# A change to a kernel

A Trainium2 kernel in raw Bass. Each change is traced through the code before it is run; then its result is given, and at the end why.

## The inputs

From the reference program:

~~~python
D_MODEL = 1024
BATCH = 1
SEQ = 256
DEPTH = 1
CHUNK = 64
SG_BLOCK = 128
A_WIDTH = 1024
A_GROUPS = 8
A_GROUP_DIM = A_WIDTH // A_GROUPS
B_WIDTH = 1024
B_GROUPS = 8
CONV_WIDTH = 3
D_FF = 4 * D_MODEL
N_BRANCHES = 2
EPS = 1e-6
IN_COLS = 2 * A_WIDTH + 3 * B_WIDTH + N_BRANCHES * D_MODEL
DEPTH_2 = 2
Q_BLOCK = 128
ROPE_THETA = 500000.0
NORM_EPS = 1e-6
N_MIXERS = 2
DA_HEADS = 8
DA_HEAD_DIM = D_MODEL // (2 * DA_HEADS)
DA_ROT = DA_HEAD_DIM // 4
MLA_HEADS = 16
MLA_Q_RANK = 384
MLA_KV_RANK = 256
MLA_NOPE = 64
MLA_ROPE = 32
MLA_V = 64
FFN_HIDDEN = 2816
N_DA_LAYERS = (DEPTH_2 + N_MIXERS - 1) // N_MIXERS
N_MLA_LAYERS = DEPTH_2 // N_MIXERS
_drawn_inputs = setup_inputs
def setup_inputs(seed=0):
    out = dict(first_inputs(seed))
    for name, value in second_inputs(seed + 1).items():
        if name != "x":
            out[name + "_2"] = value
    return out
def setup_inputs(seed=0):
    import zlib
    import numpy as np
    out = dict(_drawn_inputs(seed))
    spreads = {}
    factors = {'b_gate': 8.0,
     'attn_norm_g_2': 5.714,
     'ffn_norm_g_2': 7.228,
     'da_lam_q1_2': 8.0,
     'da_lam_k1_2': 3.233,
     'da_lam_q2_2': 2.768,
     'da_subln_g_2': 7.923,
     'mla_q_norm_g_2': 25.026,
     'mla_kv_norm_g_2': 30.852,
     'ffn_conv_b_2': 6.789,
     'final_norm_g_2': 32.211}
    for name, (base, spread) in spreads.items():
        noise = np.random.default_rng([zlib.crc32(name.encode()), seed]).standard_normal(out[name].shape)
        drawn = base * np.exp(spread * noise) if base else spread * noise
        out[name] = __import__('jax').numpy.asarray(drawn.astype(out[name].dtype))
    for name, factor in factors.items():
        out[name] = (out[name] * factor).astype(out[name].dtype)
    return out
~~~

## The kernel

This version passes the check below. Parts that the changes do not touch are left out, as marked.

~~~python
from contextlib import ExitStack
import concourse.bass as bass
from concourse import mybir
import numpy as np
ALU = mybir.AluOpType
ACT = mybir.ActivationFunctionType
AX = mybir.AxisListType
F32 = mybir.dt.float32
F32R = mybir.dt.float32r
P = 128
SEQ = 256
TT = SEQ // P
# ... lines 13 to 21 left out
DA_HEADS, DA_DIM = 8, 64
DA_ROT = DA_DIM // 4
LAMBDA_INIT = 0.2
MLA_HEADS, NOPE, ROPE, MLA_V = 16, 64, 32, 64
Q_RANK, KV_RANK = 384, 256
HEAD = NOPE + ROPE
THETA = 500000.0
RING = 4
RAW = 2
LEAD = 2
SLOT = 2048
PAIR = 2 * P
# ... lines 34 to 54 left out
N_UKV = N_MLA + 3
N_UQ = N_UKV + 2
N_WO2 = N_UQ + 8
N_FFN1 = N_WO2 + 4
N_END = N_FFN1 + 2 * FB
PLAIN = [n for n in range(N_END) if n < N_FF or N_MLA <= n < N_UKV or N_UQ <= n < N_FFN1]
def bank_of(n):
    return n % 2 if N_UQ <= n < N_WO2 else n % RING
def uses(n, bank=None):
    bank = bank_of(n) if bank is None else bank
    return sum(1 for m in PLAIN if m < n and bank_of(m) == bank)
# ... lines 66 to 71 left out
def chunk_words(n):
    n0 = gated_stage(n)
    if n0 is not None:
        return D if is_down(n - n0) else KT * PAIR
    if n == N_MLA:
        return KT * (Q_RANK + KV_RANK + ROPE - 2 * PAIR)
    if N_UQ <= n < N_WO2:
        return Q_RANK // P * PAIR
    return SLOT
def gated_stage(n):
    return next((n0 for n0 in (N_FFN0, N_FFN1) if n0 <= n < n0 + 2 * FB), None)
def raw_slot(n):
    n0 = gated_stage(n)
    return n % RAW if n0 is None else n % RAW + RAW * ((n - n0) % 4 // 2)
def loads(n):
    n0 = gated_stage(n)
    if N_UQ <= n < N_WO2:
# ... lines 89 to 128 left out
MIX, FF, QKV, FFN0, MLA, FFN1, FINAL = range(7)
# ... lines 130 to 148 left out
def build(nc, a, out):
    ctx = ExitStack()
    with ctx:
# ... lines 152 to 160 left out
        lat = sb("lat", [P, 5, 2, SEQ], F32R)
        zT = lat[:, 0:4, :, :].rearrange("p (a b) h s -> p a b h s", a=2)
# ... lines 163 to 168 left out
        ones = {w: sb(f"ones_{w}", [P, P]) for w in (D, Q_RANK, KV_RANK)}
# ... lines 170 to 187 left out
        scaled = sb("scaled", [P, SEQ])
# ... lines 189 to 211 left out
        q_sb = sb("q_sb", [P, MLA_HEADS, SEQ], F32, base_two)
# ... lines 213 to 221 left out
        raw_more = q_sb[:].rearrange("p (s a) b -> p s (a b)", s=RAW)
# ... lines 223 to 226 left out
        psum = ctx.enter_context(nc.psum_tensor("psum", [P, 8, 2, SEQ], F32))
        ups, up = psum[:, 0:2], [psum[:, 0], psum[:, 1]]
        bank = [psum[:, 2], psum[:, 3], psum[:, 6], psum[:, 7]]
        py, px = psum[:, 4], psum[:, 5]
# ... lines 231 to 235 left out
        bank_free = [sem(f"bank_free{b}") for b in range(RING)]
# ... lines 237 to 286 left out
        K0 = DA_HEADS
        def rows_bank(step, t):
            return up[t] if step == 0 else bank[ROWS_BANK[step][t]]
        def da_out_bank(c):
            return (bank[1], bank[3], up[0], up[1])[c]
        def out_bank(p):
            return bank[0] if p == 7 else bank[3]
# ... lines 294 to 305 left out
        def _(sp):
# ... lines 307 to 314 left out
            def load(n, src, i=0):
                _, kts, cols = src.shape
                dst = landing(n)[:, 0:kts * cols].rearrange("p (t c) -> p t c", c=cols)
# ... lines 318 to 320 left out
            def slot_free(n, i=0):
                if not isinstance(i, int):
                    sp.wait_ge(lo_ready, i * RING + (n - (RAW if gated_stage(n) is None else 2 * RAW) + 1))
                elif raw_before(n) is not None:
# ... lines 325 to 350 left out
            for name, rows in VEC_ROWS[1:]:
# ... lines 352 to 354 left out
                elif len(v.shape) == 2:
# ... lines 356 to 358 left out
                sp.dma_start(vec_rows[COL[name]:COL[name] + rows, 0, :], src).then_inc(vec_landed, 16)
# ... lines 360 to 424 left out
            for l, n0 in ((0, N_FFN0), (1, N_FFN1)):
                if l == 1:
# ... lines 427 to 431 left out
                    for c in range(8):
                        load_uq(N_UQ + c, w_uq[:, :, c * 2 * HEAD:(c + 1) * 2 * HEAD])
                    load_square(N_WO2, w_o2)
# ... lines 435 to 447 left out
        def _(pe):
            mm = nc.tensor.matmul
            def weight(n, part, cols, kt, c0, m):
                return whl[:, n % RING, part, kt * cols + c0:kt * cols + c0 + m]
# ... lines 452 to 463 left out
            def take(n, i=0):
                pe.wait_ge(lo_ready, i * RING + (n + 1))
                if not (isinstance(i, int) and uses(n) + i == 0):
                    pe.wait_ge(bank_free[bank_of(n)], i + uses(n))
                return bank[bank_of(n)]
            def project(n, src, i=0, cols=PAIR, blocks=((0, P), (P, P)), kts=KT, first=None, half=None):
                b = take(n, i) if half in (None, 0) else bank[bank_of(n)]
                order = [(j, kt) for j in range(len(blocks)) for kt in range(kts) if half in (None, j)]
                if first is not None:
                    order.sort(key=lambda at: at[1])
                for j, kt in order:
                    if first is not None and j == 0:
                        first(kt)
                    c0, m = blocks[j]
                    last = columns(b[0:m, j, :], n, cols, kt, c0, m, hi_lo(src, kt),
                                   j == 0 and kt == 0, kt == kts - 1)
                if half in (None, 1):
                    last.then_inc(chunk_used, 1)
            def project_tokens(n, src, first=None, half=None):
                b = take(n) if half in (None, 0) and n >= N_MIX else bank[bank_of(n)]
# ... lines 484 to 506 left out
            def turn_reciprocal(half, bank):
                for t in range(TT):
                    last = nc.tensor.transpose(bank[:, 1, t * P:(t + 1) * P], rstd[:, half, t * P:(t + 1) * P], ident)
# ... lines 510 to 512 left out
            nc.tensor.transpose(bank[3][:, 0, 0:KT], vec_rows[0:KT, 0, :], ident[0:KT, 0:KT]).then_inc(mix_turned, 1)
# ... lines 514 to 524 left out
            turn_x(bank, vtok, 0, None)
            pe.wait_ge(xn_ready, 2)
            turn_x(bank, vtok, 1, xn_turned)
# ... lines 528 to 531 left out
            def v_rows(n):
                order = [(t, at) for t in range(TT) for at in range(KT // 2)]
                for t, at in order:
# ... lines 535 to 541 left out
                    w_hi, w_lo = [weight(n, part, 2 * PAIR, at, 0, 2 * PAIR) for part in range(2)]
                    last = tokens(flat(bank[n // 2 * 2 + t]), n, w_hi, w_lo, hi_lo(hT, kt), t, kt == 0, kt == KT - 1)
# ... lines 544 to 548 left out
            def turn_vectors():
# ... lines 550 to 552 left out
                for v, rows in enumerate(VEC_TILES):
                    last = nc.tensor.transpose(pyf[:, VEC_AT[v]:VEC_AT[v] + rows], vec_rows[0:rows, v, :],
                                               ident[0:rows, 0:rows])
# ... lines 556 to 563 left out
            def mixer(i, spatial=False):
                for s in range(4):
# ... lines 566 to 571 left out
                    project(N_MIX + s, hT, i)
# ... lines 573 to 585 left out
            with pe.Fori(0, 4) as i:
                project(N_GATE, hT, i)
                pe.wait_ge(a_ready, 4)
                project(N_GATE + 1, aT, i)
                project(N_GATE + 2, hT, i)
                pe.wait_ge(c_ready, 4)
                project(N_GATE + 3, cT, i)
# ... lines 593 to 595 left out
            def project_square(n0, src, first):
                for c in range(4):
                    project(n0 + c, src, first=first if c == 0 else None)
            def ffn(l, n0, units, kts, k):
# ... lines 600 to 619 left out
                def token_sum(t, half):
                    return bank[2 * t + half].rearrange("p a b -> p (a b)")
                def down_tokens(j, m, q, i=0):
# ... lines 623 to 627 left out
                    for t in range(TT):
                        for half in range(2):
                            w_hi, w_lo = [weight(n, part, D, 0, half * D // 2, D // 2) for part in range(2)]
# ... lines 631 to 634 left out
                def down_unit(j, m, q, i=0):
# ... lines 636 to 642 left out
                    for blk in range(KT):
                        for kt in range(kts):
                            z = zT[:, q, kt + late_z(l, j, units), :, :]
                            last = columns(bank[blk // 2][:, blk % 2, :], n, D, kt, blk * P, P,
                                           (z[:, 0, :], z[:, 1, :]),
                                           begin and kt == 0 and blk % 2 == 0, end and kt == kts - 1)
# ... lines 649 to 678 left out
            def mean_rows():
                pe.wait_ge(ss_ready, sum(SUMS[:QKV]) + 1)
# ... lines 681 to 684 left out
            def rows(step, h, ts=range(TT), ats=range(KT // 2), by_tile=False):
                n = N_DA + 2 * step + h
                order = [(t, at) for t in ts for at in ats]
                if by_tile:
                    order.sort(key=lambda o: o[1])
                for t, at in order:
                    kt = h * (KT // 2) + at
                    if t == 0 and at == 0:
                        pe.wait_ge(lo_ready, n + 1)
                    if kt == 0 and step >= 2:
                        pe.wait_ge(rows_read, 2 * step + t - 2)
                    if step == 0 and t == 0:
                        pe.wait_ge(h_ready, KT * QKV + kt + 1)
                    if step == 0 and t == 1 and kt == 0:
                        pe.wait_ge(ffs[0]["up_read"], FF_UNITS)
                    w_hi, w_lo = [weight(n, part, 2 * PAIR, at, 0, 2 * PAIR) for part in range(2)]
                    last = tokens(flat(rows_bank(step, t)), n, w_hi, w_lo, hi_lo(hT, kt), t, kt == 0, kt == KT - 1)
                    if t == 0 and kt == KT - 1:
                        last.then_inc(rows_first, 1)
                    if t == TT - 1 and at == KT // 2 - 1:
                        last.then_inc(chunk_used, 1)
            def turn_rows(x, t):
# ... lines 707 to 709 left out
                for i in range(4):
                    last = nc.tensor.transpose(flat(bank[3])[:, i * P:(i + 1) * P], qk_rows[x % 2][:, t, i * P:(i + 1) * P],
# ... lines 712 to 732 left out
            def da_scores(h):
# ... lines 734 to 736 left out
                part = [slice(c * DA_DIM, (c + 1) * DA_DIM) for c in range(2)]
                scores(up, [q_sb[r, h, :] for r in part], [k_sb[r, K0 + h, :] for r in part])
            def da_turn(h):
                if h == 0:
                    pe.wait_ge(std_ready, sum(SUMS[:QKV + 1]))
# ... lines 742 to 756 left out
            def wo(c, kts):
                n = N_WO + 2 * (kts[0] // 4) + c // 2
                pe.wait_ge(lo_ready, n + 1)
                if kts[0] == 0:
                    pe.wait_ge(*((rows_read, 11), (rows_read, 12), (om_ready, 2), (om_ready, 2))[c])
                for kt in kts:
                    pe.wait_ge(om_ready, kt // 2 + 1)
                    for blk in range(2):
                        last = columns(bank[WO_BANK[c]][:, blk, :], n, 2 * PAIR, kt % 4, (c % 2 * 2 + blk) * P, P,
                                       hi_lo(mT, kt), kt == 0 and blk == 0, kt == KT - 1)
                if kts[-1] % 4 == 3 and c % 2 == 1:
                    last.then_inc(chunk_used, 1)
                elif kts[-1] == KT - 1:
                    last.then_inc(wo_done, 1)
            early, late = range(0, 2), range(2, 4)
            rows(0, 0, by_tile=True)
            rows(0, 1, (0,))
            mean_rows()
            rows(0, 1, (1,))
            rows(1, 0, (0,))
# ... lines 777 to 787 stand in the diff
            rows(2, 1, (0,))
            da_scores(0)
            rows(2, 1, (1,))
            rows(3, 0, (0,))
            da_scores(1)
            da_turn(0)
            rows(3, 0, (1,))
            da_weigh(0)
            rows(3, 1, (0,))
            da_scores(2)
            da_turn(1)
            rows(3, 1, (1,))
            da_weigh(1)
            rows(4, 0, (0,))
            turn_rows(2, 0)
            da_scores(3)
            da_turn(2)
            rows(4, 0, (1,))
            turn_rows(2, 1)
            da_weigh(2)
            rows(4, 1, (0,))
            da_turn(3)
            rows(4, 1, (1,))
            da_weigh(3)
            rows(5, 0, (0,))
            turn_rows(3, 0)
            rows(5, 0, (1,))
            turn_rows(3, 1)
            da_outputs(0)
            rows(5, 1, (0,), early)
            da_scores(4)
            da_outputs(1)
            rows(5, 1, (0,), late)
            rows(5, 1, (1,), early)
            da_scores(5)
            rows(5, 1, (1,), late)
# ... lines 824 to 849 left out
            project(N_MLA, hT, cols=160, blocks=((0, P), (64, HEAD)), first=h_tile(MLA))
            mean(MLA)
            project(N_MLA + 1, hT)
            project(N_MLA + 2, hT)
# ... lines 854 to 859 left out
            pe.wait_ge(bank_free[N_MLA % RING], uses(N_MLA) + 1)
# ... lines 861 to 863 left out
            for c in range(2):
                n = N_UKV + c
                pe.wait_ge(lo_ready, n + 1)
                for b in range(RING):
                    if c == 0:
                        pe.wait_ge(bank_free[b], uses(N_UKV, b))
                    else:
                        pe.wait_ge(k_read, b + 1)
                    for j in range(2):
                        for kt in range(2):
                            last = columns(bank[b][0:HEAD, j, :], n, D, kt, (2 * b + j) * P, HEAD,
                                           hi_lo(lat, 3 + kt), j == 0 and kt == 0, kt == 1)
# ... lines 876 to 880 left out
                for t in range(TT):
# ... lines 882 to 885 left out
                    for kt in range(2):
                        w_hi, w_lo = [whl[:, n % RING, part, kt * D:(kt + 1) * D].rearrange(
                            "p (h s e) -> p h s e", s=2, e=MLA_V)[:, :, 1, :] for part in range(2)]
                        last = tokens(up[t][:], n, w_hi, w_lo, hi_lo(lat, 3 + kt), t, kt == 0, kt == 1)
# ... lines 890 to 893 left out
                if c == 0:
                    pe.wait_ge(r_read, 1)
                    latent_mean(0, Q_RANK, (sq[1][:, 0, :], sq[2][:, 0, :], sq[2][:, 1, :]), 3)
            def mla_scores(p):
                n = N_UQ + p
                pe.wait_ge(bank_free[bank_of(n)], uses(n) + 1)
                if p == 0:
                    pe.wait_ge(v_read, 4)
                    pe.wait_ge(kpe_spread, 1)
                else:
                    pe.wait_ge(prob_ready, DA_HEADS + p)
                pair = range(2 * p, 2 * p + 2)
                scores(up, [q_sb[:, h, :] for h in pair], [k_sb[:, h, :] for h in pair])
            def mla_turn(p):
                pe.wait_ge(prob_ready, DA_HEADS + p + 1)
                turn(prob[:, p % 2], DA_HEADS + p)
            def mla_weigh(p):
                if p > 0:
                    pe.wait_ge(ov_read, p)
                pe.wait_ge(turn_read, DA_HEADS + p + 1)
# ... lines 914 to 917 left out
                pe.wait_ge(ov_read, p + 1)
                if 0 < p < 7:
                    pe.wait_ge(om_ready, 4 + p)
                for t in range(TT):
                    last = nc.tensor.transpose(out_bank(p)[:, p % 2, t * P:(t + 1) * P], otok[:, t, p * P:(p + 1) * P], ident)
                last.then_inc(o_turned, 1)
            def part(n, kts):
                b = take(n) if 0 in kts else bank[bank_of(n)]
                for kt in kts:
                    om_block(kt)
                    for blk in range(2):
                        last = columns(b[:, blk, :], n, PAIR, kt, blk * P, P, hi_lo(mT, kt),
                                       kt == 0 and blk == 0, kt == KT - 1)
                if KT - 1 in kts:
# ... lines 932 to 950 stand in the diff
            part(N_WO2, range(4, 6))
            mla_weigh(7)
            mla_outputs(6)
            mla_outputs(7)
            part(N_WO2 + 1, range(0, 6))
            part(N_WO2, range(6, 8))
            part(N_WO2 + 1, range(6, 8))
            project(N_WO2 + 2, mT)
            project(N_WO2 + 3, mT)
            ffn(2, N_FFN1, FB, 1, FFN1)
        @block.scalar
        def _(act):
            step = Steps(act, act_step)
            fn = nc.scalar.activation
            def split_hi(n, i=0):
                if isinstance(i, int):
                    n, i = n + i * RING, 0
                if n >= N_END:
                    return
                slot, w = n % RING, chunk_words(n)
                act.wait_ge(landed[raw_slot(n)], i * landed_per_pass(n) + landed_count(n))
                if not (isinstance(i, int) and n + i * RING < RING):
                    act.wait_ge(chunk_used, i * RING + (n - RING + 1))
                fn(whl[:, slot, 0, 0:w], landing(n)[:, 0:w], ACT.Copy).then_inc(hi_ready, 1)
# ... lines 975 to 980 left out
            def deviation(k, half=0):
                if k != FINAL and half == 0:
                    fn(eps[:, 1:2], eps[:, 0:1], ACT.Sqrt)
                act.wait_ge(mean_ready, sum(SUMS[:k]) + half + 1)
                both = k == QKV and half == 0
                fn(std[:, half, :], px[:, half, :], ACT.Sqrt,
                   bias=eps[:, 2:3] if both else eps[:, 0:1]).then_inc(std_ready, 1)
# ... lines 988 to 991 left out
            def round_h(kt):
                act.wait_ge(xn_turned, kt // 2 + 1)
                fn(hT[:, kt, 0, :], bank[kt // 2][:, kt % 2, :], ACT.Identity, scale=mix_g[:, kt:kt + 1]).then_inc(h_hi, 1)
# ... lines 995 to 1023 left out
            def take_v(g, t):
# ... lines 1025 to 1028 left out
                fn(vtok[:, t, 2 * g * PAIR:2 * (g + 1) * PAIR], bank[2 * g + t][:].rearrange("p a b -> p (a b)"),
                   ACT.Gelu).then_inc(bank_free[2 * g + t], 1)
            for c in range(4):
                n = N_V + c
                if n + LEAD < N_MIX:
                    split_hi_half(n + LEAD, 0)
                    split_hi_half(n + LEAD, 1)
                else:
                    split_hi(n + LEAD)
# ... lines 1038 to 1041 left out
            for t in range(TT):
                take_v(1, t)
                act.wait_ge(bank_free[t], 1)
                act.wait_ge(bank_free[2 + t], 1)
# ... lines 1046 to 1050 left out
            def mixer(i):
                n = N_MIX
                split_hi(n + LEAD, i)
                free_wait(n, i)
                if not (isinstance(i, int) and i == 0):
                    act.wait_ge(bank_free[2], i + uses(n + 2))
                fn(t_act[:, 1, :, :], bank[0][:], ACT.Copy).then_inc(bank_free[0], 1)
                split_hi(n + 1 + LEAD, i)
                split_hi(n + 2 + LEAD, i)
                act.wait_ge(bank_free[2], i + (uses(n + 2) + 1))
                fn(cT[:, bass.ds(i * 2, 2), 0, :], t_dve[:, 1, :, :], ACT.Copy).then_inc(c_hi, 1)
                split_hi(n + 3 + LEAD, i)
# ... lines 1063 to 1065 left out
                fn(t_act[:, 0, :, :], bank[3][:], ACT.Gelu).then_inc(bank_free[3], 1)
# ... lines 1067 to 1070 left out
            fn(final_g[:, KT:2 * KT], final_g[:, 0:KT], ACT.Sqrt)
            act.wait_ge(lam_sum, 1)
            fn(lam[:, 2:4], lam[:, 0:2], ACT.Exp).then_inc(lam_exp, 1)
            with act.Fori(1, 4) as i:
                mixer(i)
            with act.Fori(0, 4) as i:
                for s in range(4):
                    n = N_GATE + s
                    split_hi(n + LEAD, i)
                    if s % 2 == 0:
                        free_wait(n, i)
                        for b in range(2):
                            ins = fn(t_act[:, s // 2, b, :], bank[s][:, b, :], ACT.Sigmoid,
                                     bias=vcol[:, bass.ds(i * 2 + (COL["b_gate"] + KT * (s // 2) + b), 1)])
                        ins.then_inc(bank_free[s], 1)
# ... lines 1086 to 1101 stand in the diff
                conv = lambda tap, b, j: vcol[:, bass.ds(j + (conv_col(l - 1, tap) + FB * b), 1)]
                def unit(j, m, i=0, ahead=None):
                    q = j % 2 if isinstance(j, int) else (m // 2 + 1) % 2
                    if ahead is None:
                        ahead = (m + 3, m + 4) if l == 0 else (m + 4, m + 5)
                    def split(k):
                        if k < len(ahead):
                            split_hi(n0 + ahead[k], i)
                    if l == 0:
                        split(0)
                        split(1)
                    else:
                        last = isinstance(j, int) and j == units - 1
                        act.wait_ge(f["up_read"], j + 1)
                        for b in range(2):
# ... lines 1117 to 1124 stand in the diff
                    late = late_z(l, j, units)
                    if m > 1 and not late:
                        act.wait_ge(chunk_used, i * RING + (n0 + m + 2))
                    if l == 0:
# ... lines 1129 to 1136 stand in the diff
                deviation(k)
                if l > 0:
                    split_hi(n0 + 3)
                    fn(eps[:, 3:4], eps[:, 0:1], ACT.Silu)
                unit(0, 0, ahead=(3,) if l == 0 else (4,))
                unit(1, 1, ahead=(4,) if l == 0 else (5,))
                unit(2, 2)
                passes = units // 2 - 2
                whole = passes if l == 0 else passes - 2
                with act.Fori(0, whole) as i:
                    unit(i * 2 + 3, 4, i)
                    unit(i * 2 + 4, 6, i)
                for i in range(whole, passes):
                    unit(i * 2 + 3, 4, i)
                    unit(i * 2 + 4, 6, i)
                if l == 0:
                    unit(units - 1, 2 * units - 4)
                    split_hi(n0 + 2 * units + 1)
# ... lines 1155 to 1158 left out
                else:
                    for c in range(4):
                        act.wait_ge(f["x_done"], c + 1)
                        round_x(c, gain)
                        if k + 1 != QKV:
# ... lines 1164 to 1169 left out
            def exponentials(h, g, banks):
                act.wait_ge(neg_max, g + 1)
                if h >= 2:
                    if g < DA_HEADS:
# ... lines 1174 to 1210 left out
            def deviation_rows():
                fn(eps[:, 1:2], eps[:, 0:1], ACT.Sqrt)
                act.wait_ge(mean_ready, sum(SUMS[:QKV]) + 1)
# ... lines 1214 to 1229 left out
                fn(to, rows_bank(step, t)[:].rearrange("p a b -> p (a b)"), ACT.Copy, scale=scale).then_inc(rows_read, 1)
            def take_columns(x, t):
                act.wait_ge(rows_turned, 2 * x + t + 1)
                at = 4 * (x // 2)
                to = q_sb[:, at:at + 4, :] if x % 2 == 0 else k_sb[:, K0 + at:K0 + at + 4, :]
                fn(to[:, :, t * P:(t + 1) * P], bank[3][:].rearrange("p a (b c) -> p (a b) c", c=P),
                   ACT.Copy).then_inc(turned_read, 1)
            n = N_DA + LEAD
            split_hi(n)
            deviation_rows()
            split_hi(n + 1)
            take_rows(0, 0)
            take_rows(0, 1)
            split_hi(n + 2)
            take_columns(0, 0)
# ... lines 1245 to 1253 stand in the diff
            fn(eps[:, 3:4], eps[:, 0:1], ACT.Exp)
            take_rows(2, 0)
            exponentials(0, 0, up)
            take_rows(2, 1)
            split_hi(n + 6)
            take_turned(0)
            exponentials(1, 1, up)
            split_hi(n + 7)
            take_turned(1)
            take_rows(3, 0)
            exponentials(2, 2, up)
            take_rows(3, 1)
            split_hi(n + 8)
            output_squares(0)
            take_columns(2, 0)
# ... lines 1269 to 1271 left out
            split_hi(n + 9)
# ... lines 1273 to 1276 left out
            split_hi(n + 10)
# ... lines 1278 to 1280 left out
            split_hi(n + 11)
# ... lines 1282 to 1287 left out
            split_hi(n + 12)
# ... lines 1289 to 1291 left out
            split_hi(n + 13)
            take_turned(5)
            exponentials(6, 6, up)
            split_hi(n + 14)
# ... lines 1296 to 1301 left out
            split_hi(n + 15)
# ... lines 1303 to 1310 left out
            def latent(s):
                act.wait_ge(bank_free[(N_MLA + s) % RING], uses(N_MLA + s) + 1)
                for k in LATENTS[s]:
                    fn(lat[:, k, 0, :], hf[:, k, :], ACT.Identity, scale=latent_gain(k)).then_inc(lat_hi, 1)
# ... lines 1315 to 1322 left out
            split_hi(N_MLA + LEAD)
            deviation(MLA)
            latent(0)
            split_hi(N_MLA + 1 + LEAD)
            latent(1)
            split_hi(N_MLA + 2 + LEAD)
            latent_deviation(1, 0)
            latent(2)
            for c in range(2):
                split_hi(N_UKV + c + LEAD)
                if c == 1:
                    latent_deviation(0, 1)
                if c == 0:
                    take_reciprocal(1)
                for t in range(TT):
                    if t == 0:
                        act.wait_ge(kv_done, 5 * c + 5)
                    else:
                        free_wait(N_UKV + c)
# ... lines 1342 to 1347 stand in the diff
            for c in range(9):
                proj, sc, tn, _, ot = [lag <= c < 8 + lag for lag in range(5)]
                if ot:
                    pair_turned_out(c - 4)
                if sc:
# ... lines 1353 to 1359 stand in the diff
            pair_turned_out(6)
            pair_turned_out(7)
            square_stage(N_WO2, column("ffn_norm_g_2", KT), LEAD + 1)
            ffn(2, N_FFN1, FB, FFN1)
            y_flat = t_act[:].rearrange("p a b c -> p (a b c)")
            for t in range(TT):
                if t == 0:
                    act.wait_ge(y_sum, 1)
                else:
                    act.wait_ge(chunk_used, N_END)
                    act.wait_ge(y_sq, t)
                fn(y_flat, psum[:, 2 + 4 * t:4 + 4 * t].rearrange("p c a b -> p (c a b)"), ACT.Square,
                   accum_out=ystat[:, 0, t:t + 1]).then_inc(y_sq, 1)
                act.wait_ge(y_sq, t + 1)
                fn(ystat[:, 1, t:t + 1], ystat[:, 0, t:t + 1], ACT.Sqrt, bias=eps[:, 0:1], scale=1.0 / D).then_inc(y_std, 1)
        @block.gpsimd
        def _(pool):
            pool.wait_ge(kpe_ready, 1)
            rows = slice(NOPE, P)
            for h in range(MLA_HEADS):
                ins = nc.gpsimd.tensor_copy(k_sb[rows, h, :], hf[rows, 6, :])
            ins.then_inc(kpe_spread, 1)
        @block.vector
        def _(dve):
# ... lines 1384 to 1386 left out
            def split_lo(n, i=0):
                if isinstance(i, int):
                    n, i = n + i * RING, 0
                if n >= N_END:
                    return
                slot, w = n % RING, chunk_words(n)
                dve.wait_ge(hi_ready, i * RING + (n + 1))
                tt(whl[:, slot, 1, 0:w], landing(n)[:, 0:w], whl[:, slot, 0, 0:w].bitcast(F32),
                   ALU.subtract).then_inc(lo_ready, 1)
            def chunk_wait(n, i=0):
                dve.wait_ge(chunk_used, i * RING + (n + 1))
# ... lines 1398 to 1414 left out
            def sum_x_gain():
# ... lines 1416 to 1419 left out
                dve.wait_ge(sq_ready, sum(SQUARES[:QKV]) + 1)
# ... lines 1421 to 1428 left out
            def over_blocks(row):
                return row.unsqueeze(1).broadcast_to([row.shape[0], 2, SEQ])
# ... lines 1431 to 1438 left out
            def rest_h(kt):
                dve.wait_ge(h_hi, kt // 2 * 2 + 2)
                stt(hT[:, kt, 1, :], bank[kt // 2][:, kt % 2, :], mix_g[:, kt:kt + 1], hT[:, kt, 0, :].bitcast(F32),
# ... lines 1442 to 1449 left out
            for w in (D, Q_RANK, KV_RANK):
# ... lines 1451 to 1454 left out
            copy(mix_g[:], bank[3][:, 0, 0:KT]).then_inc(mix_g_read, 1)
# ... lines 1456 to 1495 left out
            for c in range(4):
                n = N_V + c + LEAD
# ... lines 1498 to 1500 left out
                else:
                    split_lo(n)
# ... lines 1503 to 1507 left out
            def mix_scale():
                dve.wait_ge(bsb_landed, 16)
                for g in range(A_GROUPS):
                    if g % 2 == 0:
                        dve.wait_ge(mix_done, g // 2 + 1)
                    rows = bsb[:, g:g + 1, :].broadcast_to([P, TT, P])
                    stt(mixed[:, g, :].rearrange("p (t i) -> p t i", t=TT),
                        mix_bank[g // 2][:, g % 2, :].rearrange("p (t i) -> p t i", t=TT),
                        gain("norm_v_g", g), rows, ALU.mult, ALU.add).then_inc(mix_read, 1)
# ... lines 1517 to 1525 left out
            def mixer(i, spatial=False):
                n = N_MIX
                split_lo(n + LEAD, i)
                split_lo(n + 1 + LEAD, i)
                if spatial:
                    take_vectors()
                chunk_wait(n + 1, i)
                dve.wait_ge(bank_free[0], i + (uses(n) + 1))
                own = i + (uses(n + 1) + 1)
                tt(conv_in[:, 0, :, 2:], bank[1][:], t_act[:, 1, :, :], ALU.mult).then_inc(bank_free[1], 1)
                dve.wait_ge(bank_free[1], own)
# ... lines 1537 to 1541 left out
                split_lo(n + 2 + LEAD, i)
                chunk_wait(n + 2, i)
                tt(t_dve[:, 1, :, :], conv_out[:, 0, :, :], bank[2][:], ALU.mult).then_inc(bank_free[2], 1)
# ... lines 1545 to 1547 left out
                split_lo(n + 3 + LEAD, i)
                dve.wait_ge(c_hi, i + 1)
                dve.wait_ge(bank_free[2], i + (uses(n + 2) + 1))
                tt(cT[:, bass.ds(i * 2, 2), 1, :], t_dve[:, 1, :, :], cT[:, bass.ds(i * 2, 2), 0, :].bitcast(F32),
                   ALU.subtract).then_inc(c_ready, 1)
                dve.wait_ge(bank_free[3], i + (uses(n + 3) + 1))
# ... lines 1554 to 1564 left out
            dve.wait_ge(lam_exp, 1)
            step.wait(step.mark(tt(lam[:, 4:5], lam[:, 3:4], lam[:, 2:3], ALU.subtract)))
            ts(lam[:, 5:6], lam[:, 4:5], -LAMBDA_INIT, None, ALU.add)
            with dve.Fori(0, 4) as i:
                n = N_GATE
                for s in range(4):
                    split_lo(n + s + LEAD, i)
                    if s % 2 == 1:
                        chunk_wait(n + s, i)
                        dve.wait_ge(bank_free[s - 1], i + (uses(n + s - 1) + 1))
                        tt(conv_out[:, s // 2, :, :], bank[s][:], t_act[:, s // 2, :, :],
                           ALU.mult).then_inc(bank_free[s], 1)
                        dve.wait_ge(bank_free[s], i + (uses(n + s) + 1))
                tt(t_dve[:, 0, :, :], conv_out[:, 0, :, :], conv_out[:, 1, :, :], ALU.add).then_inc(m_f, 1)
                dve.wait_ge(m_hi, i + 1)
# ... lines 1580 to 1585 stand in the diff
                    tt(xT[:, 2 * c:2 * c + 2, :], xT[:, 2 * c:2 * c + 2, :], bank[n % RING][:],
                       ALU.add).then_inc(bank_free[n % RING], 1)
                    if c < 3 and lead == LEAD:
                        split_lo(n + lead)
# ... lines 1590 to 1596 stand in the diff
            def ffn(l, n0, units, k, gain=None):
                f = ffs[l]
                def unit(j, m, i=0, ahead=None):
                    q = j % 2 if isinstance(j, int) else (m // 2 + 1) % 2
                    ahead = (m + 3, m + 4) if ahead is None else ahead
                    late = late_z(l, j, units)
                    def split(k):
                        if k < len(ahead):
                            split_lo(n0 + ahead[k], i)
                    chunk_wait(n0 + m, i)
                    scale = over_blocks(rstd[:, 0, :])
                    if l == 0:
                        tt(t_act[:, q, :, :], up[q][:], scale, ALU.mult).then_inc(f["up_read"], 1)
                        dve.wait_ge(f["up_read"], j + 1)
                        stt(t_dve[:, q, :, :], t_act[:, q, :, :], 0.0, t_act[:, q, :, :], ALU.max,
                            ALU.mult).then_inc(f["z_f"], 1)
                        split(0)
                        split(1)
                        z_lo, z_f, z_hi = zT[:, q, :, 1, :], t_dve[:, q, :, :], zT[:, q, :, 0, :]
                    else:
# ... lines 1617 to 1621 left out
                        split(0)
# ... lines 1623 to 1631 left out
                        split(1)
# ... lines 1633 to 1635 left out
                if k != FFN1:
                    split_lo(n0 + 2)
# ... lines 1638 to 1651 left out
                if l == 0:
                    unit(units - 1, 2 * units - 4)
                    split_lo(n0 + 2 * units + 1)
                else:
                    unit(units - 1, 2 * units - 5, ahead=(2 * units - 1,))
                    split_lo(n0 + 2 * units)
                    split_lo(n0 + 2 * units + 1)
                if gain is None:
                    return
                for c in range(4):
                    if c < 3:
                        dve.wait_ge(f["sum_done"], c + 1)
                    else:
                        chunk_wait(n0 + 2 * units - 1)
                    tt(xT[:, 2 * c:2 * c + 2, :], xT[:, 2 * c:2 * c + 2, :], bank[c][:], ALU.add).then_inc(f["x_done"], 1)
                    if c > 0:
                        rest_x(k + 1, c - 1, gain)
                    if k + 1 != QKV and c > 1:
                        add_pair(k + 1, c - 1)
                rest_x(k + 1, 3, gain)
                if k + 1 == QKV:
# ... lines 1673 to 1678 left out
            def take_deviation():
                dve.wait_ge(std_ready, sum(SUMS[:QKV]) + 1)
# ... lines 1681 to 1700 left out
            def pair_max(p):
                q = p % 4
                dve.wait_ge(score_done, p + 1)
                step.wait(step.mark(nc.vector.memset(ups[0:CHUNK, :, :, CHUNK:P], MASKED)))
                flat = ups.rearrange("p c a b -> p c (a b)")
                largest = stat[:, q, 0:4].rearrange("p (c t) -> p t c", t=TT)
                for t, cols in enumerate((slice(0, P), slice(P, 3 * P))):
                    ins = nc.vector.tensor_reduce(largest[:, t, :], flat[:, :, cols], AX.X, ALU.max, negate=True)
                ins.then_inc(neg_max, 1)
            def weights(h):
# ... lines 1711 to 1713 left out
                scaled = step.mark(ts(stat[:, q, 12:14], stat[:, q, 10:12], lam[:, 5:6], None, ALU.mult))
# ... lines 1715 to 1732 left out
                step.wait(step.mark(nc.vector.reciprocal(ostat[:, 2, k], ostat[:, 1, k])))
                factor = ostat[:, 2, k].rearrange("p (t b) -> p t b", t=TT).unsqueeze(3).broadcast_to([P, TT, 2, P])
                tt(opair[:, :, c], opair[:, :, c], factor, ALU.mult).then_inc(of_ready, 1)
            def split_outputs(c):
                dve.wait_ge(o_hi, c + 1)
                stt(mT[:, 2 * c:2 * c + 2, 1, :], da_out_bank(c)[:], subln[:, 0:1],
                    mT[:, 2 * c:2 * c + 2, 0, :].bitcast(F32), ALU.mult, ALU.subtract).then_inc(om_ready, 1)
            n = N_DA + LEAD
            split_lo(n)
            take_deviation()
            split_lo(n + 1)
            rope(0, 0)
            rope(0, 1)
            split_lo(n + 2)
            sum_x(QKV, 1)
# ... lines 1748 to 1755 stand in the diff
            weights(0)
            pair_max(1)
            split_lo(n + 6)
            weights(1)
            pair_max(2)
            split_lo(n + 7)
            rope(2, 0)
            weights(2)
            take_outputs(0)
            rope(2, 1)
            pair_max(3)
            split_lo(n + 8)
            weights(3)
            rope(3, 0)
            split_lo(n + 9)
            rope(3, 1)
            take_outputs(1)
            split_lo(n + 10)
            norm_outputs(0)
            norm_outputs(1)
            split_lo(n + 11)
            pair_max(4)
# ... lines 1778 to 1780 left out
            pair_max(5)
            split_lo(n + 12)
            weights(5)
            pair_max(6)
            split_lo(n + 13)
            weights(6)
            pair_max(7)
# ... lines 1788 to 1792 left out
            split_lo(n + 14)
            norm_outputs(3)
            split_outputs(3)
            split_lo(n + 15)
            for c in range(4):
                if c % 2 == 0:
                    dve.wait_ge(wo_done, c // 2 + 1)
                else:
                    chunk_wait(N_WO + 2 + c // 2)
                tt(xT[:, 2 * c:2 * c + 2, :], xT[:, 2 * c:2 * c + 2, :], bank[WO_BANK[c]][:], ALU.add).then_inc(wo_read, 1)
# ... lines 1803 to 1809 left out
            def latent_out(s):
                n = N_MLA + s
                chunk_wait(n)
                b = bank[n % RING]
# ... lines 1814 to 1816 left out
                else:
                    at = min(LATENTS[s])
                    ins = tt(hf[:, at:at + 2, :], b[:], over_blocks(rstd[:, 0, :]), ALU.mult)
                ins.then_inc(bank_free[n % RING], 1)
            def latent_rest(s):
                for k in LATENTS[s]:
                    at = sum(LATENTS, ()).index(k)
                    dve.wait_ge(lat_hi, at + 1)
                    stt(lat[:, k, 1, :], hf[:, k, :], latent_gain(k), lat[:, k, 0, :].bitcast(F32), ALU.mult,
                        ALU.subtract).then_inc(lat_ready, 1)
            split_lo(N_MLA + LEAD)
# ... lines 1828 to 1830 left out
            split_lo(N_MLA + 1 + LEAD)
            latent_out(1)
            latent_rest(1)
            split_lo(N_MLA + 2 + LEAD)
            dve.wait_ge(bank_free[N_MLA % RING], uses(N_MLA) + 1)
            rows = slice(NOPE, P)
            latent_out(2)
            dve.wait_ge(lat_std, 1)
            nc.vector.reciprocal(rstd[:, 1, :], std[:, 1, :]).then_inc(r_ready, 1)
            latent_rest(2)
            dve.wait_ge(kpe_rot, 1)
            step.mark(tt(hf[rows, 6, :], py[rows, 0, :], cos_mla[rows], ALU.mult))
            step.wait(step.mark(tt(hf[rows, 7, :], py[rows, 1, :], sin_mla[rows], ALU.mult)))
            tt(hf[rows, 6, :], hf[rows, 6, :], hf[rows, 7, :], ALU.add).then_inc(kpe_ready, 1)
            dve.wait_ge(r_ready, 2)
            for c in range(2):
                split_lo(N_UKV + c + LEAD)
                for b in range(RING):
                    dve.wait_ge(kv_done, 5 * c + b + 1)
                    h = 8 * c + 2 * b
                    tt(k_sb[0:NOPE, h:h + 2, :], bank[b][0:NOPE], over_blocks(rstd[0:NOPE, 1, :]),
                       ALU.mult).then_inc(k_read, 1)
                    if c == 1 and b == 0:
# ... lines 1854 to 1860 stand in the diff
                step.wait(step.mark(nc.vector.reciprocal(stat[:, q, 8:12], stat[:, q, 4:8])))
                factor = stat[:, q, 8:12].rearrange("p (c t) -> p t c", t=TT).unsqueeze(3).broadcast_to([P, TT, 2, MLA_V])
                dve.wait_ge(pv_done, DA_HEADS + p + 1)
                tt(otok[:, :, p * P:(p + 1) * P].rearrange("p t (c e) -> p t c e", c=2),
                   py[:, 0, :].rearrange("p (c t e) -> p t c e", c=2, t=TT), factor, ALU.mult).then_inc(ov_read, 1)
# ... lines 1866 to 1885 stand in the diff
            split_lo(N_WO2 + LEAD)
            pair_outputs(7)
            pair_rest(6)
            pair_rest(7)
            square_stage(N_WO2, FFN1, column("ffn_norm_g_2", KT), LEAD + 1)
            ffn(2, N_FFN1, FB, FFN1)
            dve.wait_ge(final_landed, 16)
            for t in range(TT):
                dve.wait_ge(y_std, t + 1)
                step.wait(step.mark(nc.vector.reciprocal(ystat[:, 2, t:t + 1], ystat[:, 1, t:t + 1])))
                for half in range(2):
                    cols = slice(half * D // 2, (half + 1) * D // 2)
                    stt(v_sb[:, t, cols], bank[2 * t + half].rearrange("p a b -> p (a b)"), ystat[:, 2, t:t + 1],
                        final_row[:, cols], ALU.mult, ALU.mult).then_inc(y_ready, 1)
def kernel(**inputs):
    import concourse.bacc as bacc
    from concourse.bass_utils import run_bass_kernel_spmd
    nc = bacc.Bacc("TRN2", target_bir_lowering=False, num_devices=1)
# ... lines 1904 to 1911 left out
~~~

## The check

Each version is built for the chip and then run in the instruction-level simulator with its race detector on. The run must end, and the outputs must be finite and agree with the reference within bounds. A version can fail by a data race, a semaphore race, a deadlock, NaN or inf, wrong values, a read of memory that it has not written, or a refusal by the build. The simulator fills memory that was never written with NaN and refuses most reads of bytes that still belong to an earlier tile. The race detector takes semaphore waits and drains, with what follows from them, as order. Queue order serves between TensorE's matmuls and transposes, except in the row-tile case below; on another engine it does not order a compute instruction's write after an earlier compute instruction's read, whatever the distance. It also counts as data races, when nothing orders them, two engines on one PSUM bank and 32-partition quadrant, reads included; two matmuls from different row tiles of one tiling mode into one bank and quadrant; and two Pool instructions in which different Q7 cores both read or both write the same 16 partitions, the cores being counted from each operand's start partition. A wait on an engine's compute instruction covers its earlier compute instructions. Most reads of SBUF or PSUM bytes last written under another tensor's name are refused, padding included.

## Change 1, to the kernel above

~~~diff
--- before.py
+++ after.py
@@ -777,11 +777,10 @@
             turn_rows(0, 0)
             rows(1, 0, (1,))
             turn_rows(0, 1)
-            rows(1, 1, (0,))
+            rows(1, 1)
+            rows(2, 0, (0,))
             pe.wait_ge(std_ready, sum(SUMS[:QKV]) + 1)
             mean(QKV, 1)
-            rows(1, 1, (1,))
-            rows(2, 0, (0,))
             turn_rows(1, 0)
             rows(2, 0, (1,))
             turn_rows(1, 1)
@@ -932,19 +931,29 @@
                     last.then_inc(chunk_used, 1)
             pe.wait_ge(k_read, 8)
             pe.wait_ge(lat_ready, 5)
-            for c in range(9):
-                proj, sc, tn, wt, ot = [lag <= c < 8 + lag for lag in range(5)]
-                if proj:
-                    project(N_UQ + c, lat, kts=Q_RANK // P)
-                if sc:
-                    mla_scores(c - 1)
+            def query(p):
+                project(N_UQ + p, lat, kts=Q_RANK // P)
+            query(0)
+            query(1)
+            mla_scores(0)
+            query(2)
+            query(3)
+            for c in range(2, 9):
+                _, _, tn, wt, ot = [lag <= c < 8 + lag for lag in range(5)]
+                mla_scores(c - 1)
+                if c + 2 < 8:
+                    query(c + 2)
                 if wt:
                     mla_weigh(c - 3)
                 if ot:
                     mla_outputs(c - 4)
+                if c == 6:
+                    part(N_WO2, range(0, 1))
+                if c == 7:
+                    part(N_WO2, range(1, 3))
                 if tn:
                     mla_turn(c - 2)
-            part(N_WO2, range(0, 4))
+            part(N_WO2, range(3, 4))
             mla_weigh(6)
             mla_outputs(5)
             mla_turn(7)
@@ -1086,16 +1095,13 @@
                 act.wait_ge(m_f, i + 1)
                 fn(mT[:, bass.ds(i * 2, 2), 0, :], t_dve[:, 0, :, :], ACT.Copy).then_inc(m_hi, 1)
             def square_stage(n0, gain, lead=LEAD):
-                if lead == LEAD:
-                    split_hi(n0 + LEAD)
+                split_hi(n0 + lead)
                 for c in range(4):
                     n = n0 + c
                     act.wait_ge(bank_free[n % RING], uses(n) + 1)
                     round_x(c, gain)
                     square_x(c)
-                    if lead > LEAD:
-                        split_hi(n + lead)
-                    elif c < 3:
+                    if c < 3:
                         split_hi(n + 1 + lead)
             def ffn(l, n0, units, k, gain=None):
                 f = ffs[l]
@@ -1117,8 +1123,7 @@
                             ins = fn(conv_out[:, q, b, :], conv_in[:, q, b, 2:], ACT.Identity, bias=conv(3, b, j),
                                      scale=conv(2, b, j))
                         ins.then_inc(f["conv_b"], 1)
-                        if not last:
-                            split(0)
+                        split(0)
                         act.wait_ge(f["conv_g"], j + 1)
                         fn(t_act[:, q, 0, :], conv_out[:, q, 0, :], ACT.Silu).then_inc(f["silu"], 1)
                     act.wait_ge(f["z_f"], j + 1)
@@ -1129,8 +1134,6 @@
                         fn(zT[:, q, :, 0, :], t_dve[:, q, :, :], ACT.Copy).then_inc(f["z_hi"], 1)
                     else:
                         fn(zT[:, q, late, 0, :], t_dve[:, q, 0, :], ACT.Copy).then_inc(f["z_hi"], 1)
-                        if last:
-                            split(0)
                         split(1)
                 if k != FFN1:
                     split_hi(n0 + 2)
@@ -1245,9 +1248,9 @@
             take_columns(0, 1)
             split_hi(n + 3)
             take_rows(1, 0)
-            deviation(QKV, 1)
             take_rows(1, 1)
             split_hi(n + 4)
+            deviation(QKV, 1)
             take_columns(1, 0)
             take_columns(1, 1)
             split_hi(n + 5)
@@ -1342,6 +1345,7 @@
                     fn(v_sb[:, t, c * 512:(c + 1) * 512].rearrange("p (a b) -> p a b", a=2), up[t][:],
                        ACT.Copy, scale=r_tok[:, TT + t:TT + t + 1]).then_inc(v_read, 1)
             split_hi(N_UQ + LEAD)
+            split_hi(N_UQ + LEAD + 1)
             def pair_turned_out(p):
                 act.wait_ge(o_turned, 4 + p + 1)
                 fn(mT[:, p, 0, :], out_bank(p)[:, p % 2, :], ACT.Copy).then_inc(o_hi, 1)
@@ -1353,7 +1357,7 @@
                     exponentials(c - 1, DA_HEADS + c - 1, up)
                 if tn:
                     take_turned(DA_HEADS + c - 2, 2)
-                if c < 8:
+                if 0 < c < 8:
                     split_hi(N_UQ + c + LEAD + 1)
             pair_turned_out(5)
             take_turned(DA_HEADS + 7, 2)
@@ -1580,6 +1584,8 @@
                 tt(mT[:, bass.ds(i * 2, 2), 1, :], t_dve[:, 0, :, :], mT[:, bass.ds(i * 2, 2), 0, :].bitcast(F32),
                    ALU.subtract).then_inc(m_ready, 1)
             def square_stage(n0, k, gain, lead=LEAD):
+                if lead > LEAD:
+                    split_lo(n0 + lead)
                 for c in range(4):
                     n = n0 + c
                     chunk_wait(n)
@@ -1590,7 +1596,7 @@
                     rest_x(k, c, gain)
                     if c > 0:
                         add_pair(k, c)
-                    if c < 3 and lead > LEAD:
+                    if 0 < c < 3 and lead > LEAD:
                         split_lo(n + lead)
                 tt(ss[:, 0, :], ss[:, 0, :], ss[:, 1, :], ALU.add).then_inc(ss_ready, 1)
                 split_lo(n0 + 3 + lead)
@@ -1748,8 +1754,8 @@
             split_lo(n + 3)
             rope(1, 0)
             rope(1, 1)
+            split_lo(n + 4)
             step.wait(step.mark(reciprocal_deviation(QKV, 1)))
-            split_lo(n + 4)
             normalise_x()
             split_lo(n + 5)
             pair_max(0)
@@ -1854,7 +1860,6 @@
                         dve.wait_ge(lat_std, 2)
                         step.wait(step.mark(nc.vector.reciprocal(rstd[:, 0, :], std[:, 0, :])))
                         step.wait(step.mark(stt(scaled[:], rstd[:, 0, :], MLA_SCALE, cos_mla, ALU.mult, ALU.mult)))
-            split_lo(N_UQ + LEAD)
             def pair_outputs(p):
                 q = p % 4
                 dve.wait_ge(prob_ready, DA_HEADS + p + 1)
@@ -1866,20 +1871,28 @@
             def pair_rest(p):
                 dve.wait_ge(o_hi, 4 + p + 1)
                 tt(mT[:, p, 1, :], out_bank(p)[:, p % 2, :], mT[:, p, 0, :].bitcast(F32), ALU.subtract).then_inc(om_ready, 1)
-            for c in range(9):
-                proj, sc, _, wt, ot = [lag <= c < 8 + lag for lag in range(5)]
-                if proj:
-                    n = N_UQ + c
-                    chunk_wait(n)
-                    tt(q_sb[:, 2 * c:2 * c + 2, :], bank[bank_of(n)], over_blocks(scaled[:]),
-                       ALU.mult).then_inc(bank_free[bank_of(n)], 1)
-                if sc:
+            def take_query(p):
+                n = N_UQ + p
+                chunk_wait(n)
+                tt(q_sb[:, 2 * p:2 * p + 2, :], bank[bank_of(n)], over_blocks(scaled[:]),
+                   ALU.mult).then_inc(bank_free[bank_of(n)], 1)
+            take_query(0)
+            split_lo(N_UQ + LEAD)
+            take_query(1)
+            split_lo(N_UQ + LEAD + 1)
+            for c in range(1, 9):
+                if c > 1:
                     pair_max(DA_HEADS + c - 1)
-                    if c < 8:
-                        split_lo(N_UQ + c + LEAD)
-                if wt:
+                else:
+                    pair_max(DA_HEADS)
+                    take_query(2)
+                if c + 2 < 8:
+                    take_query(c + 2)
+                if 1 < c < 8:
+                    split_lo(N_UQ + c + LEAD)
+                if c >= 3:
                     pair_outputs(c - 3)
-                if ot:
+                if c >= 4:
                     pair_rest(c - 4)
             pair_outputs(6)
             pair_rest(5)
~~~

### Trace

1. The hunks, in order.
- PE, DA stage: `mean(QKV, 1)` and its `std_ready` wait move after `rows(1, 1)` and `rows(2, 0, (0,))`. Touches px, the row banks, chunk_used.
- PE, MLA loop: `query(p)` is issued two pairs ahead (0, 1, scores 0, 2, 3, then c+2). `part(N_WO2, ...)` is spread over c = 6, c = 7 and after. Touches banks 0 and 1, bank_free, lo_ready, chunk_used.
- ACT `square_stage`: the `split_hi` calls are regrouped.
- ACT ffn unit, l = 1: `split(0)` of the last unit comes earlier (two hunks).
- ACT, DA stage: `deviation(QKV, 1)` goes after `split_hi(n + 4)`.
- ACT, MLA: `split_hi(N_UQ + LEAD + 1)` moves before the loop, which now splits for 0 < c < 8.
- DVE `square_stage`: with lead > LEAD, the first split goes before the loop (two hunks).
- DVE, DA stage: `split_lo(n + 4)` goes before the reciprocal.
- DVE, MLA: `split_lo(N_UQ + LEAD)` moves after the first query read, and the loop becomes `take_query(c + 2)` followed by `split_lo(N_UQ + c + LEAD)` (two hunks).

2. DA stage, PE against ACT and DVE. Does the later mean close a cycle? `rows(2, 0, (0,))` has n = N_DA+4 and waits `lo_ready >= N_DA+5`. With n = N_DA+2 on DVE, `split_lo(n + 2)` is chunk N_DA+4, and it stands before `split_lo(n + 3)` and the reciprocal. Its other wait is `rows_read >= 2*2+0-2 = 2`, met by `take_rows(0, 0)` and `take_rows(0, 1)`. Neither needs the second deviation.

3. ACT at `split_hi(n + 4)` is chunk N_DA+6, which waits `chunk_used >= N_DA+3`. That is `rows(1, 0, (1,))`, issued before the mean. Its load waits for lo_ready N_DA+5, again `split_lo(n + 2)`. ACT then reaches `deviation(QKV, 1)`, whose `mean_ready` wait is met by the PE mean. DVE's `split_lo(n + 4)` needs only hi_ready N_DA+7, which ACT gives before the deviation. No cycle shows here. The `take_rows(1, t)` reads go ahead without the second deviation, and the relative order of the row matmuls is unchanged. The bodies of `mean` and `ROWS_BANK` are left out, so their bank is not judged.

4. Split order in `square_stage`. ACT with lead 3: n0+3, then n0+4, +5, +6 for c = 0, 1, 2. DVE with lead 3: n0+3, then c = 1 gives +4, c = 2 gives +5, and the last line gives +6. Both are consecutive with no repeat. With lead 2, ACT is as it was: +2, +3, +4, +5. The counts close.

5. Last ffn unit, l = 1. `split(0)` now comes before the `conv_g` wait. DVE's last unit is `unit(units - 1, 2 * units - 5, ahead=(2 * units - 1,))`. If ACT splits the same chunk n0+2u-1, it waits `chunk_used >= n0+2u-4`, i.e. chunk n0+2u-5 consumed, the unit's own up chunk. ACT has already waited `up_read >= j+1`, and DVE gives up_read after its `chunk_wait`. The matching ACT call is left out, but the printed DVE call shows no cycle.

6. MLA, ACT splits. The loop gives N_UQ+4 at c = 1 up to N_UQ+10 at c = 7, with +2 and +3 beforehand; `square_stage` follows with N_WO2+3 = N_UQ+11. `split_hi(N_UQ+4)` waits `chunk_used >= N_UQ+1`, that is, query(0) done. Its load waits lo_ready N_UQ+3, that is, `split_lo(N_UQ+2)`, which DVE does before the loop. Chunk N_UQ+4 can therefore have its hi half ready early.

7. MLA, what PE needs. `query(p)` calls `project(N_UQ + p, ...)`, then `take(n)`, which does `pe.wait_ge(lo_ready, i * RING + (n + 1))`. So:
- query(2): lo_ready >= N_UQ+3
- query(3): lo_ready >= N_UQ+4
- query(4), at c = 2: lo_ready >= N_UQ+5
- query(7), at c = 5: lo_ready >= N_UQ+8

8. MLA, what DVE gives, by hand. The `UKV` loop ends with `split_lo(N_UKV+1+LEAD)` = N_UQ+1, so lo_ready = N_UQ+2.
- `take_query(0)` waits `chunk_used >= N_UQ+1`; query(0) needs lo_ready N_UQ+1. Met.
- `split_lo(N_UQ+2)`: lo_ready = N_UQ+3.
- `take_query(1)`: query(1) needs N_UQ+2. Met.
- `split_lo(N_UQ+3)`: lo_ready = N_UQ+4.
- c = 1: `pair_max(DA_HEADS)`, then `take_query(2)`, then `take_query(3)`, since c+2 = 3 < 8. Query(3) needs N_UQ+4. Met. `if 1 < c < 8` is false, so no split; lo_ready stays N_UQ+4.
- c = 2: `pair_max(DA_HEADS + 1)`, then `take_query(4)`, and only afterwards `split_lo(N_UQ + 2 + 2)`.

9. Is the c = 2 order satisfiable? `take_query(4)` begins with `chunk_wait(n)`, n = N_UQ+4: `dve.wait_ge(chunk_used, N_UQ+5)`. The increment comes from the last matmul of query(4), at `last.then_inc(chunk_used, 1)`. Query(4) waits lo_ready N_UQ+5. The count is N_UQ+4, and the missing increment is from `split_lo(N_UQ+4)`, behind `take_query(4)` on DVE's own stream. PE waits for DVE and DVE for PE.

10. Could another increment fill either count? Every printed lo_ready increment is in `split_lo` on DVE, with none between the c = 1 queries and `take_query(4)`. For chunk_used, chunks are consumed one by one in PE program order. After query(3) the count is N_UQ+4, and PE's next steps are `mla_scores(1)` and query(4); the scores increment no chunk count, going by the chunk numbering that every `chunk_wait` uses. The pair `part`/`project` for N_WO2 is issued later. Nothing fills it.

11. Check against the numbering before the change: DVE at iteration c took query c, then split N_UQ+c+2, so the split ran two chunks ahead of the read. Now the read is of query c+2 while the split is still N_UQ+c+2. The lead has become zero with the split on the wrong side, which agrees with step 9.

12. Does PE get stuck sooner elsewhere? Query(2) waits for bank_free of query(0)'s bank, given by `take_query(0)`; query(3) for that of query(1). `mla_scores(1)` waits `prob_ready >= DA_HEADS+1`, from the first pair's exponentials, which follow `pair_max(DA_HEADS)`. `pair_max` at c = 2 gets its scores. All of this proceeds, and query(4) is the blocking point.

13. Remaining places. `part(N_WO2, range(0, 1))` at c = 6 needs lo_ready N_WO2+1 = N_UQ+9, from `split_lo` at DVE c = 6, and bank_free after the query reads. It is never reached.

14. Weighing. The fault is certain on every schedule: a two-engine cycle between DVE's chunk_used wait in `take_query(4)` and PE's lo_ready wait in query(4). The new orders ahead of it (DA mean, ACT splits, queries 0 to 3) showed no unordered access in the printed lines. The forecast is a deadlock in the MLA query stage.

Verdict before the run: it deadlocks (chance of passing: 3 in 100).

### Result

The version deadlocked.

~~~text
DeadlockException: Deadlock detected!
simulate(): machine quiescent with 13 timeline(s) still parked — deadlock:
  Core 0: PE waits for DVE, DVE waits for PE.
  The program has branches, so an instruction said to be still to come may never run.
  Core 0: PE is stuck at I-4197 (EventSemaphore, just before kernel.py:456): lo_ready (Sem105) is 141 and must be >= 142. DVE I-7650 (TensorTensor, kernel.py:1398) would add 1, but comes 1 instruction after I-7648, where DVE is stuck; 23 more instructions would add to it.
  Core 0: DVE is stuck at I-7648 (TensorTensor, kernel.py:1877): chunk_used (Sem106) is 141 and must be >= 142. PE I-4215 (Matmult, kernel.py:458) would add 1, but comes 18 instructions 
~~~

## Trying a fix

Step 9 found this fault. PE's `lo_ready` wait for 142 is query(4)'s; DVE's `chunk_used` wait for 142 is `take_query(4)`'s, so N_UQ is 137. The split of chunk N_UQ+4 must precede that read at c = 2, and likewise through c = 5.

~~~diff
--- before.py
+++ after.py
@@ -1887,8 +1887,8 @@
                     pair_max(DA_HEADS)
                     take_query(2)
+                if 1 < c < 8:
+                    split_lo(N_UQ + c + LEAD)
                 if c + 2 < 8:
                     take_query(c + 2)
-                if 1 < c < 8:
-                    split_lo(N_UQ + c + LEAD)
                 if c >= 3:
                     pair_outputs(c - 3)
~~~

At c = 2 to 5 each split gives the count its query needs. ACT makes the matching hi half one iteration earlier, after exponentials and turns that need only earlier queries, so no new cycle shows. Split order and totals stay unchanged. The failing run stopped before the spread `part(N_WO2, ...)` calls and the regrouped `square_stage` splits of N_WO2; their counts close in the printed lines, but left-out loads and shared memory leave some risk. Chance of passing: 87 in 100.

The patched version passed the check.

The pass confirms the new order and, for this check, the spread `part` calls and regrouped splits; no run tested those hunks alone, and the patched version was not run on a chip. The patch cures the fault and keeps the early queries on PE and the early `take_query` reads on DVE. The split of chunk N_UQ+c+2 still follows `pair_max(DA_HEADS + c - 1)`, as it did before change 1: at c = 2 to 5, query(c+2) on PE cannot start until DVE has finished both.

## Why change 1 failed

The rule comes from the code: each engine's stream is in order, so a split that PE needs before it can raise `chunk_used` must stand ahead of DVE's wait for that count. Before the change the split ran two chunks ahead of the read, and that lead protected the loop. The Trainium skill's hang guide names unsatisfiable semaphore waits as a cause of hangs, so a chip would hang too (not run).

The trace in hindsight. Steps 8 and 9 decided it, and they hold. Steps 1 and 5 name only l = 1, but the changed lines are in the branch for every l other than 0, so they also run in the printed `ffn(2, N_FFN1, FB, FFN1)`. Step 10 rested partly on the left-out body of `scores` and on the chunk numbering; the result settles it. Steps 3 and 5 set aside left-out lines (`mean`, `ROWS_BANK`, the last unit's ACT call); the failing run got past the DA stage, and the patched version, which keeps those edits, settles them for the check.

To carry over. When a software pipeline is made to consume stages further ahead, recount for each engine's stream whether the step that prepares chunk n still comes before the wait for chunk n's consumption.
